# Extra TensorE transposes at four points of the schedule, and the head-norm squares and root moved one step later

A Trainium2 kernel in raw Bass, reviewed for correctness before it was run.

## The reference

~~~python
import jax, jax.numpy as jnp
from jax import lax
import numpy as np
import math
D_MODEL = 2048
BATCH = 1
SEQ = 256
DEPTH = 1
CHUNK = 64
HG_HEADS = 8
HG_DK = 128
HG_DV = 128
HG_WIDTH = HG_HEADS * HG_DV
AT_HEADS = 16
AT_DH = 64
AT_WIDTH = AT_HEADS * AT_DH
LEFT_CHUNKS = 8
BAND = (LEFT_CHUNKS + 1) * CHUNK
REL_CLIP = 256
N_REL = 2 * REL_CLIP + 1
D_FF = 4 * D_MODEL
N_BRANCH = 2
EPS = 1e-6
D_IN = 4 * HG_WIDTH + 3 * AT_WIDTH + N_BRANCH * D_MODEL
SPLIT_POINTS = (HG_WIDTH, 2 * HG_WIDTH, 3 * HG_WIDTH, 4 * HG_WIDTH,
                4 * HG_WIDTH + AT_WIDTH, 4 * HG_WIDTH + 2 * AT_WIDTH, 4 * HG_WIDTH + 3 * AT_WIDTH)
def rms_norm(x, w):
    xf = x.astype(jnp.float32)
    y = xf * lax.rsqrt(jnp.mean(xf * xf, axis=-1, keepdims=True) + EPS)
    return (y * w.astype(jnp.float32)).astype(x.dtype)
def hgrn2_scan(q, k, v, log_g):
    B, H, T, DK = q.shape
    DV = v.shape[-1]
    nc = T // CHUNK
    def to_chunks(a):
        return a.reshape(B, H, nc, CHUNK, a.shape[-1]).transpose(2, 0, 1, 3, 4)
    causal = jnp.tril(jnp.ones((CHUNK, CHUNK), dtype=bool))
    def step(S, inp):
        qc, kc, vc, gc = inp
        b = jnp.cumsum(gc, axis=2)
        o_inter = jnp.einsum('bhtk,bhkv->bhtv', qc * jnp.exp(b), S)
        diff = b[:, :, :, None, :] - b[:, :, None, :, :]
        decay = jnp.exp(jnp.where(causal[:, :, None], diff, -jnp.inf))
        scores = jnp.einsum('bhtk,bhtsk,bhsk->bhts', qc, decay, kc)
        o_intra = jnp.einsum('bhts,bhsv->bhtv', scores, vc)
        b_last = b[:, :, -1:, :]
        S_new = jnp.exp(b_last[:, :, 0, :])[..., None] * S + jnp.einsum(
            'bhsk,bhsv->bhkv', kc * jnp.exp(b_last - b), vc)
        return S_new, o_inter + o_intra
    S0 = jnp.zeros((B, H, DK, DV), jnp.float32)
    _, o = lax.scan(step, S0, (to_chunks(q), to_chunks(k), to_chunks(v), to_chunks(log_g)))
    return o.transpose(1, 2, 0, 3, 4).reshape(B, H, T, DV)
def chunk_band_attention(q, k, v, rel_bias):
    B, H, T, Dh = q.shape
    nc = T // CHUNK
    pad = LEFT_CHUNKS * CHUNK
    kp = jnp.pad(k, ((0, 0), (0, 0), (pad, 0), (0, 0)))
    vp = jnp.pad(v, ((0, 0), (0, 0), (pad, 0), (0, 0)))
    idx = (jnp.arange(nc) * CHUNK)[:, None] + jnp.arange(BAND)[None, :]
    kb = kp[:, :, idx, :]
    vb = vp[:, :, idx, :]
    qc = q.reshape(B, H, nc, CHUNK, Dh)
    valid = idx >= pad
    t = jnp.arange(CHUNK)
    j = jnp.arange(BAND)
    rel = t[:, None] + pad - j[None, :]
    rel_idx = jnp.clip(rel, -REL_CLIP, REL_CLIP) + REL_CLIP
    bias = rel_bias[:, rel_idx].astype(jnp.float32)
    s = jnp.einsum('bhnqd,bhnkd->bhnqk', qc, kb).astype(jnp.float32) * (Dh ** -0.5) + bias[:, None]
    s = jnp.where(valid[:, None, :], s, -jnp.inf)
    p = jax.nn.softmax(s, axis=-1).astype(v.dtype)
    o = jnp.einsum('bhnqk,bhnkd->bhnqd', p, vb)
    return o.reshape(B, H, T, Dh)
def mixer_block(u, w_in, lb, hg_norm_w, rel_bias, w_branch_a, w_branch_b, w_out):
    B, T, _ = u.shape
    z = u @ w_in
    hq, hf, hi, hg, aq, ak, av, gates = jnp.split(z, SPLIT_POINTS, axis=-1)
    def to_heads(a, h):
        return a.reshape(B, T, h, -1).transpose(0, 2, 1, 3)
    f = jax.nn.sigmoid(hf.astype(jnp.float32))
    g = lb + (1.0 - lb) * f
    log_g = jnp.log(g)
    kk = 1.0 - g
    q = jax.nn.silu(hq.astype(jnp.float32)) * (HG_DK ** -0.5)
    o = hgrn2_scan(to_heads(q, HG_HEADS), to_heads(kk, HG_HEADS),
                   to_heads(hi.astype(jnp.float32), HG_HEADS), to_heads(log_g, HG_HEADS))
    o = o.transpose(0, 2, 1, 3)
    o = rms_norm(o, hg_norm_w) * jax.nn.silu(hg.reshape(B, T, HG_HEADS, HG_DV).astype(jnp.float32))
    y_a = o.reshape(B, T, HG_WIDTH).astype(u.dtype)
    ya = chunk_band_attention(to_heads(aq, AT_HEADS), to_heads(ak, AT_HEADS),
                              to_heads(av, AT_HEADS), rel_bias)
    y_b = ya.transpose(0, 2, 1, 3).reshape(B, T, AT_WIDTH)
    gate_a, gate_b = jnp.split(jax.nn.sigmoid(gates), 2, axis=-1)
    merged = gate_a * (y_a @ w_branch_a) + gate_b * (y_b @ w_branch_b)
    return merged @ w_out
def first_inputs(seed: int = 0) -> dict:
    key = jax.random.key(seed)
    ks = jax.random.split(key, 13)
    f32 = jnp.float32
    x = jax.random.normal(ks[0], (BATCH, SEQ, D_MODEL), f32)
    w_in = jax.random.normal(ks[1], (DEPTH, D_MODEL, D_IN), f32) * D_MODEL ** -0.5
    lb_logits = jax.random.normal(ks[2], (DEPTH + 1, HG_WIDTH), f32)
    hg_norm_w = 1.0 + 0.02 * jax.random.normal(ks[3], (DEPTH, HG_DV), f32)
    rel_bias = 0.1 * jax.random.normal(ks[4], (DEPTH, AT_HEADS, N_REL), f32)
    w_branch_a = jax.random.normal(ks[5], (DEPTH, HG_WIDTH, D_MODEL), f32) * HG_WIDTH ** -0.5
    w_branch_b = jax.random.normal(ks[6], (DEPTH, AT_WIDTH, D_MODEL), f32) * AT_WIDTH ** -0.5
    w_out = jax.random.normal(ks[7], (DEPTH, D_MODEL, D_MODEL), f32) * D_MODEL ** -0.5
    norm_mix_w = 1.0 + 0.02 * jax.random.normal(ks[8], (DEPTH, D_MODEL), f32)
    norm_mlp_w = 1.0 + 0.02 * jax.random.normal(ks[9], (DEPTH, D_MODEL), f32)
    w_up = jax.random.normal(ks[10], (DEPTH, D_MODEL, D_FF), f32) * D_MODEL ** -0.5
    w_down = jax.random.normal(ks[11], (DEPTH, D_FF, D_MODEL), f32) * D_FF ** -0.5
    norm_final_w = 1.0 + 0.02 * jax.random.normal(ks[12], (D_MODEL,), f32)
    return {"x": x, "w_in": w_in, "lb_logits": lb_logits, "hg_norm_w": hg_norm_w,
            "rel_bias": rel_bias, "w_branch_a": w_branch_a, "w_branch_b": w_branch_b,
            "w_out": w_out, "norm_mix_w": norm_mix_w, "norm_mlp_w": norm_mlp_w,
            "w_up": w_up, "w_down": w_down, "norm_final_w": norm_final_w}
def first_block(x, w_in, lb_logits, hg_norm_w, rel_bias, w_branch_a, w_branch_b, w_out,
              norm_mix_w, norm_mlp_w, w_up, w_down, norm_final_w):
    lb_all = jnp.cumsum(jax.nn.softmax(lb_logits.astype(jnp.float32), axis=0), axis=0)
    h = x
    for l in range(DEPTH):
        h = h + mixer_block(rms_norm(h, norm_mix_w[l]), w_in[l], lb_all[l], hg_norm_w[l],
                            rel_bias[l], w_branch_a[l], w_branch_b[l], w_out[l])
        u = rms_norm(h, norm_mlp_w[l])
        h = h + jnp.square(jax.nn.relu(u @ w_up[l])) @ w_down[l]
    return rms_norm(h, norm_final_w)
N_META = 16
GRID_W = 64
Q_BLOCK = 128
HEAD_DIM = 128
MIX_WIDTH = D_MODEL
A_WIDTH = MIX_WIDTH // 2
A_HEADS = A_WIDTH // HEAD_DIM
A_KV_HEADS = 2
A_GROUP = A_HEADS // A_KV_HEADS
B_WIDTH = MIX_WIDTH - A_WIDTH
B_V_DIM = HEAD_DIM
B_QK_DIM = HEAD_DIM // 2
B_HEADS = B_WIDTH // B_V_DIM
ROPE_THETA = 10000.0
NORM_EPS = 1e-6
A_Q_COLS = A_HEADS * HEAD_DIM
A_KV_COLS = A_KV_HEADS * HEAD_DIM
A_GATE_COLS = A_WIDTH
B_QK_COLS = B_HEADS * 2 * B_QK_DIM
B_V_COLS = B_HEADS * B_V_DIM
B_GATE_COLS = B_WIDTH
IN_PROJ_SIZES = (A_Q_COLS, A_KV_COLS, A_KV_COLS, A_GATE_COLS,
                 B_QK_COLS, B_QK_COLS, B_V_COLS, B_GATE_COLS)
IN_PROJ_WIDTH = sum(IN_PROJ_SIZES)
SPLIT_POINTS_2 = tuple(int(c) for c in np.cumsum(IN_PROJ_SIZES)[:-1])
def rmsnorm(x, g):
    xf = x.astype(jnp.float32)
    r = lax.rsqrt(jnp.mean(xf * xf, axis=-1, keepdims=True) + NORM_EPS)
    return (xf * r * g.astype(jnp.float32)).astype(x.dtype)
def alibi_slopes(n_heads):
    return 2.0 ** (-8.0 * (jnp.arange(n_heads, dtype=jnp.float32) + 1.0) / n_heads)
def axial_angles(grid_pos):
    axis_dim = HEAD_DIM // 2
    inv_freq = ROPE_THETA ** (-jnp.arange(0, axis_dim, 2, dtype=jnp.float32) / axis_dim)
    return grid_pos.astype(jnp.float32)[:, None] * inv_freq[None, :]
def rope_half(x, ang):
    x1, x2 = jnp.split(x, 2, axis=-1)
    c, s = jnp.cos(ang), jnp.sin(ang)
    return jnp.concatenate([x1 * c - x2 * s, x2 * c + x1 * s], axis=-1)
def axial_rope(x, ang_row, ang_col):
    xf = x.astype(jnp.float32)
    xr, xc = jnp.split(xf, 2, axis=-1)
    return jnp.concatenate([rope_half(xr, ang_row), rope_half(xc, ang_col)], axis=-1).astype(x.dtype)
def sweep_query_blocks(attend, qs, qpos):
    meta_out = attend(tuple(q[..., :N_META, :] for q in qs), qpos[:N_META])
    n_real = qpos.shape[0] - N_META
    n_blk = n_real // Q_BLOCK
    def to_blocks(a):
        a = a[..., N_META:, :]
        a = a.reshape(a.shape[:-2] + (n_blk, Q_BLOCK, a.shape[-1]))
        return jnp.moveaxis(a, -3, 0)
    blk_q = tuple(to_blocks(q) for q in qs)
    blk_pos = qpos[N_META:].reshape(n_blk, Q_BLOCK)
    out = lax.map(lambda args: attend(args[0], args[1]), (blk_q, blk_pos))
    out = jnp.moveaxis(out, 0, -3)
    out = out.reshape(out.shape[:-3] + (n_real, out.shape[-1]))
    return jnp.concatenate([meta_out, out], axis=-2)
def heads_first(t, n_heads, d):
    b, l, _ = t.shape
    return t.reshape(b, l, n_heads, d).transpose(0, 2, 1, 3)
def gqa_axial_mixer(qa, ka, va, q_g, k_g, ang_row, ang_col, pos):
    b, l, _ = qa.shape
    q = axial_rope(rmsnorm(heads_first(qa, A_HEADS, HEAD_DIM), q_g), ang_row, ang_col)
    k = axial_rope(rmsnorm(heads_first(ka, A_KV_HEADS, HEAD_DIM), k_g), ang_row, ang_col)
    v = heads_first(va, A_KV_HEADS, HEAD_DIM)
    q = q.reshape(b, A_KV_HEADS, A_GROUP, l, HEAD_DIM)
    scale = 1.0 / math.sqrt(HEAD_DIM)
    def attend(qs, qpos):
        s = jnp.einsum('bkgqd,bksd->bkgqs', qs[0], k).astype(jnp.float32) * scale
        p = jax.nn.softmax(s, axis=-1)
        return jnp.einsum('bkgqs,bksd->bkgqd', p.astype(v.dtype), v)
    o = sweep_query_blocks(attend, (q,), pos)
    return o.transpose(0, 3, 1, 2, 4).reshape(b, l, A_WIDTH)
def diff_attn_mixer(qb, kb, vb, lq1, lk1, lq2, lk2, sub_g, lambda_init, pos):
    b, l, _ = qb.shape
    q = qb.reshape(b, l, B_HEADS, 2, B_QK_DIM).transpose(0, 2, 3, 1, 4)
    k = kb.reshape(b, l, B_HEADS, 2, B_QK_DIM).transpose(0, 2, 3, 1, 4)
    q1, q2 = q[:, :, 0], q[:, :, 1]
    k1, k2 = k[:, :, 0], k[:, :, 1]
    v = heads_first(vb, B_HEADS, B_V_DIM)
    lam = (jnp.exp(jnp.sum(lq1.astype(jnp.float32) * lk1.astype(jnp.float32)))
           - jnp.exp(jnp.sum(lq2.astype(jnp.float32) * lk2.astype(jnp.float32)))
           + lambda_init)
    slopes = alibi_slopes(B_HEADS)
    kpos = pos.astype(jnp.float32)
    scale = 1.0 / math.sqrt(B_QK_DIM)
    def attend(qs, qpos):
        dist = jnp.abs(qpos.astype(jnp.float32)[:, None] - kpos[None, :])
        bias = -slopes[:, None, None] * dist[None]
        s1 = jnp.einsum('bhqd,bhkd->bhqk', qs[0], k1).astype(jnp.float32) * scale + bias
        s2 = jnp.einsum('bhqd,bhkd->bhqk', qs[1], k2).astype(jnp.float32) * scale + bias
        a = jax.nn.softmax(s1, axis=-1) - lam * jax.nn.softmax(s2, axis=-1)
        return jnp.einsum('bhqk,bhkd->bhqd', a.astype(v.dtype), v)
    o = sweep_query_blocks(attend, (q1, q2), pos)
    o = rmsnorm(o, sub_g) * (1.0 - lambda_init)
    return o.transpose(0, 2, 1, 3).reshape(b, l, B_WIDTH)
def second_inputs(seed: int = 0) -> dict:
    key = jax.random.key(seed)
    ks = jax.random.split(key, 13)
    f32 = jnp.float32
    return {
        "x": jax.random.normal(ks[0], (BATCH, SEQ, D_MODEL), f32),
        "meta_tokens": jax.random.normal(ks[1], (N_META, D_MODEL), f32),
        "pre_norm_g": 1.0 + 0.02 * jax.random.normal(ks[2], (DEPTH, D_MODEL), f32),
        "w_in": jax.random.normal(ks[3], (DEPTH, D_MODEL, IN_PROJ_WIDTH), f32) * D_MODEL ** -0.5,
        "q_norm_g": 1.0 + 0.02 * jax.random.normal(ks[4], (DEPTH, HEAD_DIM), f32),
        "k_norm_g": 1.0 + 0.02 * jax.random.normal(ks[5], (DEPTH, HEAD_DIM), f32),
        "lambda_q1": 0.1 * jax.random.normal(ks[6], (DEPTH, B_QK_DIM), f32),
        "lambda_k1": 0.1 * jax.random.normal(ks[7], (DEPTH, B_QK_DIM), f32),
        "lambda_q2": 0.1 * jax.random.normal(ks[8], (DEPTH, B_QK_DIM), f32),
        "lambda_k2": 0.1 * jax.random.normal(ks[9], (DEPTH, B_QK_DIM), f32),
        "subln_g": 1.0 + 0.02 * jax.random.normal(ks[10], (DEPTH, B_V_DIM), f32),
        "w_out": jax.random.normal(ks[11], (DEPTH, MIX_WIDTH, D_MODEL), f32) * MIX_WIDTH ** -0.5,
        "post_norm_g": 1.0 + 0.02 * jax.random.normal(ks[12], (DEPTH, D_MODEL), f32),
    }
def second_block(x, meta_tokens, pre_norm_g, w_in, q_norm_g, k_norm_g, lambda_q1, lambda_k1,
              lambda_q2, lambda_k2, subln_g, w_out, post_norm_g):
    b, n_real, _ = x.shape
    meta = jnp.broadcast_to(meta_tokens.astype(x.dtype)[None], (b, N_META, D_MODEL))
    h = jnp.concatenate([meta, x], axis=1)
    seq_len = N_META + n_real
    pos = jnp.arange(seq_len, dtype=jnp.int32)
    rows = n_real // GRID_W
    grid_row = jnp.concatenate([jnp.zeros((N_META,), jnp.int32),
                                jnp.repeat(jnp.arange(rows, dtype=jnp.int32), GRID_W)])
    grid_col = jnp.concatenate([jnp.zeros((N_META,), jnp.int32),
                                jnp.tile(jnp.arange(GRID_W, dtype=jnp.int32), rows)])
    ang_row = axial_angles(grid_row)
    ang_col = axial_angles(grid_col)
    for layer in range(DEPTH):
        lambda_init = 0.8 - 0.6 * math.exp(-0.3 * layer)
        hn = rmsnorm(h, pre_norm_g[layer])
        proj = jnp.einsum('bld,dc->blc', hn, w_in[layer])
        qa, ka, va, ga, qb, kb, vb, gb = jnp.split(proj, SPLIT_POINTS_2, axis=-1)
        ya = gqa_axial_mixer(qa, ka, va, q_norm_g[layer], k_norm_g[layer],
                             ang_row, ang_col, pos) * jax.nn.silu(ga)
        yb = diff_attn_mixer(qb, kb, vb, lambda_q1[layer], lambda_k1[layer], lambda_q2[layer],
                             lambda_k2[layer], subln_g[layer], lambda_init, pos) * jax.nn.silu(gb)
        y = jnp.einsum('blc,cd->bld', jnp.concatenate([ya, yb], axis=-1), w_out[layer])
        h = h + rmsnorm(y, post_norm_g[layer])
    return h[:, N_META:, :]
def setup_inputs(seed=0):
    out = dict(first_inputs(seed))
    for name, value in second_inputs(seed + 1).items():
        if name != "x":
            out[name + "_2"] = value
    return out
def reference(
    x, w_in, lb_logits, hg_norm_w, rel_bias, w_branch_a, w_branch_b, w_out, norm_mix_w,
    norm_mlp_w, w_up, w_down, norm_final_w, meta_tokens_2, pre_norm_g_2, w_in_2, q_norm_g_2,
    k_norm_g_2, lambda_q1_2, lambda_k1_2, lambda_q2_2, lambda_k2_2, subln_g_2, w_out_2,
    post_norm_g_2,
):
    x = first_block(
        x, w_in, lb_logits, hg_norm_w, rel_bias, w_branch_a, w_branch_b, w_out, norm_mix_w,
        norm_mlp_w, w_up, w_down, norm_final_w,
    )
    return second_block(
        x, meta_tokens_2, pre_norm_g_2, w_in_2, q_norm_g_2, k_norm_g_2, lambda_q1_2,
        lambda_k1_2, lambda_q2_2, lambda_k2_2, subln_g_2, w_out_2, post_norm_g_2,
    )
_drawn_inputs = setup_inputs
def setup_inputs(seed=0):
    import zlib
    import numpy as np
    out = dict(_drawn_inputs(seed))
    spreads = {}
    factors = {'hg_norm_w': 6.973,
     'rel_bias': 6.157,
     'norm_mix_w': 4.584,
     'norm_mlp_w': 2.704,
     'q_norm_g_2': 8.0,
     'k_norm_g_2': 8.0,
     'lambda_q1_2': 3.106,
     'subln_g_2': 4.403,
     'post_norm_g_2': 3.845}
    for name, (base, spread) in spreads.items():
        noise = np.random.default_rng([zlib.crc32(name.encode()), seed]).standard_normal(out[name].shape)
        drawn = base * np.exp(spread * noise) if base else spread * noise
        out[name] = __import__('jax').numpy.asarray(drawn.astype(out[name].dtype))
    for name, factor in factors.items():
        out[name] = (out[name] * factor).astype(out[name].dtype)
    return out
~~~

## The kernel before

This version passed the check below.

Parts that the change does not touch are left out, as marked.

~~~python
import math
from contextlib import ExitStack
import numpy as np
import concourse.bass as bass
from concourse import mybir
ACT = mybir.ActivationFunctionType
ALU = mybir.AluOpType
AX = mybir.AxisListType
F32 = mybir.dt.float32
F32R = mybir.dt.float32r
P = 128
D = 2048
T = 256
NT = T // P
META = 16
TM = T + META
KT = D // P
HG = 8
AH = 16
DH = 64
N_REL = 513
REL_CLIP = 256
H2 = 8
KV2 = 2
EPS = 1e-6
MASKED = -1e30
CW = 512
CK = 2
NC = KT // CK
SLOTS = 4
X_PLACE = 48
ARENA_PLACE = 16
LEAD = 4
C_IN = 0
G_IN = 22
C_BR = C_IN + G_IN * NC
C_OUT = C_BR + 4 * NC
C_FF = C_OUT + 4 * NC
QUARTERS = 4
# ... lines 40 to 42 left out
ROPE_SETS = (0, 1, 0)
OUT_COLS = (((0, 1024), (1024, 2048)), ((0, 1024), (1024, 1536), (1536, 2048)))
C_OUT2 = C_IN2 + G_IN2 * NC
C_END = C_OUT2 + 4 * NC
SETS_BEFORE_2 = (G_IN + 8 + 4 + 32) // 2
LEVELS = 9
G_LEVEL = 5
G_HGOUT = G_LEVEL + LEVELS
G_ATT = 16
J_B = 6
B_UNITS = H2 * NT
UNITS = 2 * B_UNITS
POS_B = 1
POS_BN = 22
POS_BT = 26
POS_A = (31, *range(33, 40), *range(41, 48), 49)
LAMBDA_INIT = 0.8 - 0.6 * math.exp(-0.3 * 0)
N_CONST = 8
N_VEC = 8
VEC_ROWS = 68
Z_STEP = {g: n for n, g in enumerate([0, 1, 2, 3, 6, 7])}
N_E1 = len(Z_STEP)
def unit_at(pos):
    if POS_B <= pos < POS_B + B_UNITS:
        return pos - POS_B
    if pos in POS_A:
        return B_UNITS + POS_A.index(pos)
    return None
def program(nc, x, w_in, lb_logits, hg_norm_w, rel_bias, w_branch_a, w_branch_b, w_out, norm_mix_w,
# ... lines 72 to 74 left out
    with ExitStack() as ctx:
        def sb(name, shape, dt=F32):
            return ctx.enter_context(nc.sbuf_tensor(name, shape, dt))
        def sem(name):
            return ctx.enter_context(nc.semaphore(name))
# ... lines 80 to 88 left out
        mhi, mlo = [v[:, KT * T:KT * TM].rearrange("p (k m) -> p k m", k=KT) for v in x_flat]
        ident = sb("ident", [P, P])
        ones = sb("ones", [P, P])
        vecs = sb("vecs", [P, VEC_ROWS])
# ... lines 93 to 99 left out
        with ExitStack() as tmp:
            x0_lo = tmp.enter_context(nc.sbuf_tensor("x0_lo", [P, T], F32R))
# ... lines 102 to 109 left out
        rinv = sb("rinv", [P, 4, 2])
        b_sums = sb("b_sums", [P, 4, B_UNITS])
        rs_b, ss_b, rn_b = [b_sums[:, i, :] for i in range(3)]
        cos_t = sb("cos_t", [P, TM])
# ... lines 114 to 116 left out
        ps = ctx.enter_context(nc.psum_tensor("ps", [P, 8, 512], F32))
        def at(name, kib, shape, dt=F32):
            with ExitStack() as tmp:
                if kib:
                    tmp.enter_context(nc.sbuf_tensor(name + "_pad", [P, int(kib * 256)], F32))
                return tmp.enter_context(nc.sbuf_tensor(name, shape, dt))
# ... lines 123 to 134 left out
        ak = at("ak", 40, [P, HG, T])
        av = at("av", 48, [P, NT, AH * DH])
        g_even = at("g_even", 56, [P, HG * T])
        g_odd = at("g_odd", 64, [P, HG * T // 2])
        cross = at("cross", 56, [P, HG, P])
        acc = at("acc", 68, [P, HG * NT, P])
        pairs = at("pairs", 76, [P, HG, P])
        masked = at("masked", 80, [P, HG, P])
# ... lines 143 to 156 left out
        rel_a = at("rel_a", 96, [P, 2, 2, P])
        prob = at("prob", 108, [P, 3, 3 * P])
        prob_t = at("prob_t", 112.5, [P, 2, 3 * P])
        part_a = at("part_a", 88, [P, 4, T])
# ... lines 161 to 170 left out
        fin_w = at("fin_w", 80, [P, D])
        kb = at("kb", 0, [P, H2, TM])
        qb = at("qb", 8.5, [P, H2, T])
        v_nat = at("v_nat", 17, [P, 10, NT, P])
# ... lines 175 to 180 left out
        oa = at("oa", 60.0625, [P, H2, T])
        o_nat = at("o_nat", 60.0625, [P, B_UNITS, P])
        ob = at("ob", 68.0625, [P, H2, T])
        pt2 = at("pt2", 76.5, [P, 2, 3 * P])
# ... lines 185 to 225 left out
        hg_s, hg_m, hg_acc, hg_q, hg_k, hg_g = [sem(n) for n in ("hg_s", "hg_m", "hg_acc", "hg_q", "hg_k", "hg_g")]
        hg_o, hg_os, hg_o2, hg_ss, hg_sd, hg_rs, hg_t, hg_y, hg_hi, ya_ready = [sem(n) for n in (
            "hg_o", "hg_os", "hg_o2", "hg_ss", "hg_sd", "hg_rs", "hg_t", "hg_y", "hg_hi", "ya_ready")]
        at_s, at_nm, at_exp, at_p, at_t, at_pt, at_pv, at_hi, at_y = [sem(n) for n in (
            "at_s", "at_nm", "at_exp", "at_p", "at_t", "at_pt", "at_pv", "at_hi", "at_y")]
# ... lines 231 to 252 left out
        def spread(a, *dims):
            return bass.AP(a.tensor, a.offset, [list(a.ap[0])] + [list(d) for d in dims])
        def row_all(w, n):
            return bass.AP(w.tensor, w.offset, [[0, P], [1, n]])
        def set_of(j):
            return j % 2
# ... lines 259 to 280 left out
        def _(sp):
            def chunk(c0, k, src):
# ... lines 283 to 285 left out
                sp.dma_start(raw[:, k % SLOTS], src).then_inc(raw_in[k % SLOTS], 16)
            def rows(w, k, cols):
                return w[:, CK * k:CK * k + CK, cols]
            sp.dma_start(ident[:], identity).then_inc(ident_in, 16)
            sp.dma_start(mix_rows[:], norm_mix_w[0].rearrange("(k p) -> k p", p=P)).then_inc(mix_in, 16)
            for c in range(4):
                cols = slice(c * CW, (c + 1) * CW)
                sp.dma_start(x_nat[:, :, cols], x[0, :, cols].rearrange("(t p) d -> p t d", p=P)).then_inc(x_in[c], 16)
                if c == 0:
                    first = rows(w_in_t, 0, slice(0, CW))
                    sp.dma_start(raw[:, 0, 0], first[:, 0]).then_inc(half_in, 16)
                    sp.dma_start(raw[:, 0, 1], first[:, 1]).then_inc(raw_in[0], 16)
                else:
                    chunk(C_IN, c, rows(w_in_t, c, slice(0, CW)))
            for k in range(4, NC):
                chunk(C_IN, k, rows(w_in_t, k, slice(0, CW)))
            with sp.Fori(1, G_IN) as g:
                for k in range(NC):
                    chunk(C_IN + NC * g, k, rows(w_in_t, k, bass.ds(g * CW, CW)))
            sp.wait_ge(at_s, AH)
            sp.dma_start(h[:], x[0].rearrange("(t p) d -> p t d", p=P)).then_inc(h_in, 16)
            with sp.Fori(0, 4) as n:
                for k in range(NC):
                    w = w_a_t if k < NC // 2 else w_b_t
                    chunk(C_BR + NC * n, k, rows(w, k % (NC // 2), bass.ds(n * CW, CW)))
            with sp.Fori(0, 4) as n:
                for k in range(NC):
                    chunk(C_OUT + NC * n, k, rows(w_out_t, k, bass.ds(n * CW, CW)))
            with sp.Fori(0, QUARTERS) as q:
                with sp.Fori(0, 4) as n:
                    for k in range(NC):
                        chunk(C_FF + 8 * NC * q + NC * n, k, rows(w_up_t, k, bass.ds(q * D + n * CW, CW)))
                with sp.Fori(0, 4) as n:
                    for k in range(NC):
                        chunk(C_FF + 8 * NC * q + 4 * NC + NC * n, k,
                              w_down_t[:, bass.ds(q * KT + CK * k, CK), bass.ds(n * CW, CW)])
            for j, col in enumerate(IN2_COLS):
                for k in range(NC):
                    chunk(C_IN2 + NC * j, k, rows(w_in2_t, k, slice(col, col + CW)))
            with sp.Fori(0, 4) as n:
                for k in range(NC):
                    chunk(C_OUT2 + NC * n, k, rows(w_out2_t, (k + NC // 2) % NC, bass.ds(n * CW, CW)))
            i = 0
            for t in range(NT):
# ... lines 330 to 333 left out
            sp.wait_ge(stored, 16 * i)
        @block.tensor
        def _(pe):
            mm = nc.tensor.matmul
            def chunk_t(c0, k, kt0, xh, xl, outs, n, first, last, shared=True):
                first_chunk = isinstance(c0, int) and c0 + k == C_IN
# ... lines 340 to 365 left out
            def blocks(s):
                return [pset(s)[:, b, :] for b in range(4)]
            def turn_group(b, n, freed):
                pe.wait_ge(set_free[n % 2], freed)
                if n >= 2:
                    pe.wait_ge(x_ready, KT * b + 4 * n - 4)
                for i in range(4):
                    kt = 4 * n + i
                    for t in range(NT):
                        ins = nc.tensor.transpose(turned(n, i)[:, t * P:(t + 1) * P],
                                                  h[:, t, kt * P:(kt + 1) * P], ident[:])
                    if i % 2 == 1:
                        ins.then_inc(n_tr, 1)
            def turn_start(c):
                pe.wait_ge(x_in[c], 16)
                if c >= 2:
                    pe.wait_ge(x_ready, 4 * c - 4)
                for kt in range(4 * c, 4 * c + 4):
                    for t in range(NT):
                        o = (kt % 2) * T + t * P
                        ins = nc.tensor.transpose(ps[:, 4 + (kt % 8) // 2, o:o + P],
                                                  x_nat[:, t, kt * P:(kt + 1) * P], ident[:])
                    if kt % 2 == 1:
                        ins.then_inc(n_tr, 1)
            def turn_meta():
                pe.wait_ge(m_un, 1)
                for kt in range(KT):
                    ins = nc.tensor.transpose(ps[:, 7, kt * META:(kt + 1) * META],
                                              meta_nat[:, kt * P:(kt + 1) * P], ident[0:META, 0:META])
                ins.then_inc(m_tr, 1)
            pe.wait_ge(ident_in, 16)
            pe.wait_ge(mix_in, 16)
            nc.tensor.transpose(ps[:, 3, 0:KT], mix_rows[:], ident[0:KT, 0:KT]).then_inc(mix_t, 1)
            def warm(n):
                for i in range(n):
                    nc.tensor.transpose(ps[:, 2, 0:P], ident[:], ident[:])
            def turn_vectors():
                pe.wait_ge(vec_in, 16 * N_VEC)
                pe.wait_ge(mix_ready, 1)
                nc.tensor.transpose(ps[:, 3, 0:VEC_ROWS], stage[:], ident[0:VEC_ROWS, 0:VEC_ROWS]).then_inc(vec_t, 1)
            def row_scale():
                pe.wait_ge(m_diag, NT)
                pe.wait_ge(x_ready, 12)
                for t in range(NT):
                    ins = mm(ps[:, 4, t * P:(t + 1) * P], ones[:], diag_m[:, t, :], start=True, stop=True)
                ins.then_inc(m_row, 1)
            def level_scores(level):
                pe.wait_ge(hg_m, 2 * level) if level else None
                if level:
                    pe.wait_ge(hg_q, level)
                if 1 <= level < LEVELS - 1:
                    pe.wait_ge(hg_kb, level)
                if level == LEVELS - 1:
                    pe.wait_ge(hg_k, level - 1)
                if level == 0:
                    for i in range(HG * NT):
                        hd, toks = i // NT, slice((i % NT) * P, (i % NT + 1) * P)
                        ins = mm(misc[:, i // 4, (i % 4) * P:(i % 4 + 1) * P], kr[:, hd, toks],
                                 qp[:, hd, (1 - i % NT) * P:(2 - i % NT) * P], start=True, stop=True)
                elif level < LEVELS - 1:
                    hb = 2 ** (level - 1)
                    both_tiles = [2 * hb, P // (2 * hb)], [P + hb, 2], [1, hb]
                    for hd in range(HG):
                        ins = mm(misc[:, hd // 4, (hd % 4) * P:(hd % 4 + 1) * P],
                                 k_both[:, hd, :], spread(qp[:, hd, 0:1], *both_tiles),
                                 start=True, stop=True)
                else:
# ... lines 433 to 436 left out
            def hg_output():
                pe.wait_ge(hg_acc, 2 * (LEVELS - 3) + 2)
                pe.wait_ge(hg_m, 2 * LEVELS)
                for hd in range(HG):
                    cols = slice(hd * P, (hd + 1) * P)
                    o = (hd % 2) * T
                    mm(misc[:, hd // 2, o:o + P], v_hg[:, 0, cols], acc[:, NT * hd, :],
                       start=True, stop=True)
                    mm(misc[:, hd // 2, o + P:o + T], v_hg[:, 1, cols], acc[:, NT * hd + 1, :],
                       start=True, stop=False)
                    ins = mm(misc[:, hd // 2, o + P:o + T], v_hg[:, 0, cols], cross[:, hd, :],
# ... lines 448 to 455 left out
            def att_scores(u):
                if u == 0:
                    pe.wait_ge(hg_sd, 4)
                else:
                    pe.wait_ge(at_nm, u)
# ... lines 461 to 464 left out
            def att_turn(u):
# ... lines 466 to 468 left out
                for i in range(3):
                    ins = nc.tensor.transpose(ps[:, 5, i * P:(i + 1) * P],
                                              prob[:, u % 3, i * P:(i + 1) * P], ident[:])
                ins.then_inc(at_t, 1)
            def att_values(u):
# ... lines 474 to 478 left out
                mm(o[:, 0:T], av[:, 0, cols], prob_t[:, u % 2, 0:T], start=True, stop=True)
                mm(o[:, P:T], av[:, 1, cols], prob_t[:, u % 2, T:T + P],
                   start=False, stop=True, skip_group_check=True).then_inc(at_pv, 1)
            for g in range(G_IN):
                c0, s = C_IN + NC * g, g % 2
                if g >= 2:
                    pe.wait_ge(set_free[s], g // 2)
                if g == G_LEVEL:
                    pe.wait_ge(meta_ready, 1)
                natural = g in (4, 5, 12, 13)
                for k in range(NC):
                    if g == 0:
                        if k == 0:
                            warm(11)
                            turn_start(0)
                            warm(9)
                        if k < 3:
                            turn_start(k + 1)
                        if k == 3:
                            turn_vectors()
                        if k == 6:
                            row_scale()
                        pe.wait_ge(x_ready, CK * (k + 1))
                    if natural:
                        chunk_n(c0, k, CK * k, uhi, ulo, s, k == 0, k == NC - 1)
                    else:
                        chunk_t(c0, k, CK * k, uhi, ulo, blocks(s), T, k == 0, k == NC - 1)
                    if k == 0 and g == 2:
                        turn_meta()
                    if k == 1 and G_LEVEL <= g < G_HGOUT:
                        level_scores(g - G_LEVEL)
                    if k == 1 and g == G_HGOUT:
                        hg_output()
                    if k == 6 and g == G_HGOUT:
                        hg_squares()
                    slot, odd = divmod(NC * (g - G_ATT) + k, 2)
                    if g >= G_ATT and not odd and slot < AH + 3:
                        if slot >= 3:
                            att_values(slot - 3)
                        if 2 <= slot < AH + 2:
                            att_turn(slot - 2)
                        if slot < AH:
                            att_scores(slot)
            pe.wait_ge(ya_ready, 4)
            with pe.Fori(0, 4) as n:
                c0 = C_BR + NC * n
                for s, (yh, yl) in enumerate(((ya_hi, ya_lo), (yb_hi, yb_lo))):
                    pe.wait_ge(set_free[s], G_IN // 2 + n)
                    if s == 1:
                        pe.wait_ge(at_y, AH // 2)
                    for k in range(NC // 2):
                        chunk_t(c0, NC // 2 * s + k, CK * k, yh, yl, blocks(s), T, k == 0, k == NC // 2 - 1)
            for n in range(4):
                pe.wait_ge(set_free[n % 2], G_IN // 2 + 4 + n // 2)
                for k in range(NC):
                    if n == 0:
                        pe.wait_ge(br_ready, k // 2 + 1)
                    if n >= 1 and k == 2:
                        turn_group(1, n - 1, out_free[n - 1])
                    chunk_n(C_OUT + NC * n, k, CK * k, uhi, ulo, n % 2, k == 0, k == NC - 1)
            def quarter(q, first=False, last=False):
                c0 = C_FF + 8 * NC * q
                for g in range(4):
                    pe.wait_ge(set_free[g % 2], G_IN // 2 + 6 + 4 * q + g // 2)
                    for k in range(NC):
                        if first and g == 0:
                            if k == 2:
                                turn_group(1, 3, out_free[3])
                            pe.wait_ge(x_ready, KT + CK * (k + 1))
                        chunk_t(c0 + NC * g, k, CK * k, x2hi, x2lo, blocks(g % 2), T, k == 0, k == NC - 1)
                for g in range(4):
                    pe.wait_ge(set_free[g % 2], G_IN // 2 + 8 + 4 * q + g // 2)
                    for k in range(NC):
                        pe.wait_ge(up_ready, 4 * q + k // 2 + 1)
                        uh, ul = (ya_hi, ya_lo) if k < NC // 2 else (yb_hi, yb_lo)
                        if last and g >= 1 and k == 2:
                            turn_group(2, g - 1, down_free[g - 1])
# ... lines 556 to 558 left out
            def values_turn(b):
# ... lines 560 to 564 left out
                o = ps[:, 4 + b % 4, :]
                nc.tensor.transpose(o[:, 0:P], v_t[:, b, 0:P], ident[:])
                nc.tensor.transpose(o[:, P:T], v_t[:, b, P:T], ident[:])
                nc.tensor.transpose(o[0:META, T:T + P], v_t[:, b, T:TM], ident[:]).then_inc(vt_t[b % 2], 1)
            def rope_squares(n, s):
                pe.wait_ge(nr_ev, 2 * n + 1)
# ... lines 571 to 585 left out
            def scores(u):
                hd, t = divmod(u % B_UNITS, NT)
                if u == 0:
                    for i in range(2):
                        pe.wait_ge(vt_c[i], 5)
                if u < B_UNITS:
                    if hd in (0, H2 // 2) and t == 0:
                        jq = 5 if hd == 0 else 6
# ... lines 594 to 596 left out
                    for i in range(2):
                        f = slice(DH * i, DH * i + DH)
                        ins = mm(ps[:, 4 + i, 0:TM], qb[f, hd, t * P:(t + 1) * P], kb[f, hd, :],
                                 start=True, stop=True)
                    ins.then_inc(u_s, 1)
                else:
                    if hd in (0, H2 // 2) and t == 0:
                        pe.wait_ge(nr_done, 2 + hd // (H2 // 2))
                    if u == B_UNITS:
                        pe.wait_ge(bn_copied[0], 1)
                        pe.wait_ge(bn_copied[1], 1)
                    if u >= B_UNITS + 2:
                        pe.wait_ge(u_exp, u - 1)
                    mm(ps[:, 4 + u % 2, 0:TM], qa[:, hd, t * P:(t + 1) * P], ka[:, hd // (H2 // KV2), :],
                       start=True, stop=True).then_inc(u_s, 1)
            def weights_turn(u):
                pe.wait_ge(u_p, u + 1)
                if u >= 1:
                    pe.wait_ge(u_pt, u)
                if u == B_UNITS:
                    pe.wait_ge(bn_copied[0], 2)
                    pe.wait_ge(bn_copied[1], 2)
                p = p2[:, u % 4].rearrange("p a c -> p (a c)")
                for i in range(3):
                    ins = nc.tensor.transpose(ps[:, 6, i * P:(i + 1) * P], p[:, i * P:(i + 1) * P], ident[:])
                ins.then_inc(u_t, 1)
            def values(u):
                pe.wait_ge(u_pt, u + 1)
                if u >= 1:
                    pe.wait_ge(u_o, u)
                hd = u % B_UNITS // NT
                vh = hd if u < B_UNITS else 8 + hd // (H2 // KV2)
                parts = (v_nat[:, vh, 0, :], v_nat[:, vh, 1, :], v_meta[:, vh, :])
                for i, v in enumerate(parts):
                    w = pt2[:, u % 2, i * P:(i + 1) * P]
                    l, r = (w, v) if u < B_UNITS else (v, w)
                    ins = mm(ps[:, 7, 0:P], l, r, start=i == 0, stop=i == 2)
                ins.then_inc(u_pv, 1)
            def b_turn(i):
                if i == 0:
                    pe.wait_ge(u_nm, B_UNITS)
                    pe.wait_ge(u_pt, B_UNITS)
                    pe.wait_ge(u_o, B_UNITS)
                pe.wait_ge(bn_n, i + 1)
                for u in range(8 * i, 8 * i + 8):
                    ins = nc.tensor.transpose(ps[:, 4 + u // 4, (u % 4) * P:(u % 4 + 1) * P], o_nat[:, u, :], ident[:])
                ins.then_inc(bn_t, 1)
            def side(pos):
                if unit_at(pos - 4) is not None:
                    values(unit_at(pos - 4))
                if unit_at(pos - 3) is not None:
                    weights_turn(unit_at(pos - 3))
                if unit_at(pos) is not None:
                    scores(unit_at(pos))
                if pos in (POS_BT, POS_BT + 1):
                    b_turn(pos - POS_BT)
            pe.wait_ge(c_in, 16 * N_CONST)
            pe.wait_ge(m_hi_placed, 1)
            pe.wait_ge(m_lo_placed, 1)
            for j in range(G_IN2):
                c0 = C_IN2 + NC * j
                kv = j < 5
                if kv:
                    pe.wait_ge(set_free[j % 2], SETS_BEFORE_2 + j // 2)
                    if j == 0:
                        pe.wait_ge(x_ready, 2 * KT + 12)
                    elif j == 1:
                        pe.wait_ge(r_ready, 1)
                    else:
                        pe.wait_ge(kvb_free[j % 2], j // 2)
                    outs = [ps[:, b + i, 0:TM] for b in kv_banks(j) for i in range(2)]
                else:
                    s = set_of(j)
                    pe.wait_ge(set_free[s], need2[j])
                    outs = blocks(s)
                for k in range(NC):
                    if j == 0:
                        if k == 2:
                            turn_group(2, 3, down_free[3])
                        pe.wait_ge(x_ready, 2 * KT + CK * (k + 1))
                        if k == NC - 1:
                            pe.wait_ge(r_diag, NT)
                            pe.wait_ge(x_ready, 3 * KT)
                            for t in range(NT):
                                ins = mm(ps[:, 6, t * P:(t + 1) * P], ones[:], diag[:, t, :], start=True, stop=True)
                            ins.then_inc(r_mm, 1)
                    if j == 5:
                        pe.wait_ge(hi_packed, CK * k + CK - 1)
                        pe.wait_ge(lo_packed, CK * k + CK)
                    xh, xl = (xhi, xlo) if kv else (uhi, None)
# ... lines 687 to 712 left out
        def _(act):
# ... lines 714 to 801 left out
            def hg_root(i):
                act.wait_ge(hg_ss, 1)
                f(rs_hg[:, 2 * i:2 * i + 2, :], misc[:, i, :].rearrange("p (x c) -> p x c", x=2), ACT.Ln,
                  bias=eps_t[:], scale=1.0 / P).then_inc(hg_sd, 1)
            def hg_inverse(i):
                v = rs_hg[:, 2 * i:2 * i + 2, :]
                act.wait_ge(hg_sd, i + 1)
                f(v, v, ACT.Exp, scale=-0.5).then_inc(hg_rs, 1)
            def hg_upper(i):
                act.wait_ge(hg_y, i + 1)
                f(ya_hi[:, 2 * i:2 * i + 2, :], o_hg[:, 2 * i:2 * i + 2, :], ACT.Copy).then_inc(hg_hi, 1)
            def att_exp(u):
                act.wait_ge(at_nm, u + 1)
                for t, cols in enumerate((slice(0, P), slice(P, 3 * P))):
                    f(prob[:, u % 3, cols], prob[:, u % 3, cols], ACT.Exp, bias=nm[:, u % 3, t:t + 1],
                      scale=-1.0, accum_out=rsum[:, u % 3, t:t + 1]).then_inc(at_exp, 1)
            def att_copy(u):
                act.wait_ge(at_t, u + 1)
                if u >= 2:
                    act.wait_ge(at_pv, u - 1)
                f(prob_t[:, u % 2, :], ps[:, 5, 0:3 * P], ACT.Copy).then_inc(at_pt, 1)
            def att_upper(j):
                act.wait_ge(at_pv, 2 * (j + 1))
                f(yb_hi[:, j, :], ps[:, 6 + j % 2, 0:T], ACT.Copy).then_inc(at_hi, 1)
            for g in range(G_IN):
                for k in range(NC):
                    split_hi(C_IN + NC * g, LEAD + k)
                    if g == 0 and k == 1:
                        act.wait_ge(n_sum, 1)
                        f(ss[:, 0:2], ss[:, 0:2], ACT.Sqrt, bias=eps_t[:], scale=1.0 / D).then_inc(n_sd, 1)
                    if g == 0 and k == 5:
                        act.wait_ge(vec_ready, 1)
                    if g == 1 and k == 2:
                        start_meta()
                    if g == 2 and k == 1:
                        act.wait_ge(m_w, 1)
                        f(mhi, meta_t[:], ACT.Copy).then_inc(m_hi, 1)
                    if G_LEVEL <= g < G_HGOUT - 2 and k == NC - 1:
                        k_gather(g - G_LEVEL + 1)
                    if g == G_HGOUT and 2 <= k <= 5:
                        hg_copy(k - 2)
                    if g == G_HGOUT and k == 7:
                        for i in range(4):
                            hg_root(i)
                    if g == G_HGOUT + 1 and k % 2 == 0:
                        hg_inverse(k // 2)
                    if g == G_HGOUT + 3 and k % 2 == 0:
                        hg_upper(k // 2)
                    slot, odd = divmod(NC * (g - G_ATT) + k, 2)
                    if g >= G_ATT and odd and slot < AH + 3:
                        if 2 <= slot < AH + 2:
                            att_copy(slot - 2)
                        if slot < AH:
                            att_exp(slot)
                        if slot >= 4 and slot % 2 == 0:
                            att_upper((slot - 4) // 2)
                evac_in(g)
            with act.Fori(0, 4) as n:
                for k in range(NC):
                    split_hi(C_BR + NC * n, LEAD + k)
                act.wait_ge(br_m, n + 1)
                f(uhi[:, bass.ds(4 * n, 4), :], both[:], ACT.Copy).then_inc(br_hi, 1)
            def h_squares(n, free, done, into):
                act.wait_ge(set_free[n % 2], free)
                for t in range(NT):
                    cols = slice(n * CW, (n + 1) * CW)
                    square(1, n, h[:, t, cols], (into, junk_b)[t][:, cols], t, done)
            def scaled_squares(n):
                act.wait_ge(f_w, n + 1)
                for t in range(NT):
                    cols = slice(n * CW, (n + 1) * CW)
                    square(2, n, h[:, t, cols], (junk3, junk3_b)[t][:, cols], t, n_ss)
            for n in range(4):
                for k in range(NC):
                    split_hi(C_OUT + NC * n, LEAD + k)
# ... lines 877 to 944 left out
            def unit_exp(u):
                act.wait_ge(u_nm, u + 1)
                if u < B_UNITS:
                    for i, total in enumerate((rs_b[:, u:u + 1], rsum[:, u % 4, 1:2])):
                        ins = f(p2[:, u % 4, i, :], p2[:, u % 4, i, :], ACT.Exp, bias=nm[:, u % 4, i:i + 1],
# ... lines 950 to 962 left out
            def side(pos):
                if unit_at(pos - 3) is not None:
                    unit_copy(unit_at(pos - 3))
                if unit_at(pos - 1) is not None:
                    unit_exp(unit_at(pos - 1))
                if 0 <= pos - 5 - POS_B < B_UNITS:
                    unit_squares(pos - 5 - POS_B)
                if pos == POS_BN + 1:
                    act.wait_ge(bn_ms, 1)
                    f(rn_b, rn_b, ACT.Ln, scale=1.0 / P).then_inc(bn_sd, 1)
                    act.wait_ge(bn_sd, 1)
                    f(rn_b, rn_b, ACT.Exp, scale=-0.5).then_inc(bn_sd, 1)
                if pos in (POS_BT + 1, POS_BT + 2):
                    i = pos - POS_BT - 1
                    act.wait_ge(bn_t, i + 1)
                    f(ob[:, 4 * i:4 * i + 2, :], ps[:, 4 + 2 * i, :].rearrange("p (x c) -> p x c", x=2),
# ... lines 979 to 1040 left out
        def _(dve):
# ... lines 1042 to 1084 left out
            def start_rows(k):
# ... lines 1086 to 1088 left out
                if k == 1:
# ... lines 1090 to 1092 left out
                    for t in range(NT):
                        ts(diag_m[:, t, :], ident[:], rstd[:, t:t + 1], None, ALU.mult).then_inc(m_diag, 1)
                if k == 3:
                    dve.wait_ge(vec_t, 1)
# ... lines 1097 to 1163 left out
            def level_mask(level, i):
# ... lines 1165 to 1171 left out
                if level == 0:
                    if i == 0:
                        dve.wait_ge(mask_in, 16)
                    tt(acc[:, 8 * i:8 * i + 8, :],
                       misc[:, 2 * i:2 * i + 2, :].rearrange("p b (x c) -> p (b x) c", x=4),
                       spread(masks[:, 0, :], [0, 8], [1, P]), ALU.mult).then_inc(hg_m, 1)
# ... lines 1178 to 1212 left out
            def att_bias(u):
# ... lines 1214 to 1219 left out
                for i, bias in enumerate((ra[:, ::-1], rb[:, 0:P], rb[:, P:T][:, ::-1])):
                    ins = stt(out=prob[:, u % 3, i * P:(i + 1) * P], in0=ps[:, 4, i * P:(i + 1) * P], scalar=-1.0,
                              in1=bias, op0=ALU.mult, op1=ALU.subtract)
                own(ins)
                own(nc.vector.tensor_reduce(nm[:, u % 3, 0:1], prob[:, u % 3, 0:P], AX.X, ALU.min))
                nc.vector.tensor_reduce(nm[:, u % 3, 1:2], prob[:, u % 3, P:3 * P], AX.X, ALU.min).then_inc(at_nm, 1)
            def att_inverse(u):
                dve.wait_ge(at_exp, 2 * (u + 1))
                own(nc.vector.reciprocal(rinv[:, u % 3, :], rsum[:, u % 3, :]))
                for t, cols in enumerate((slice(0, P), slice(P, 3 * P))):
                    ts(prob[:, u % 3, cols], prob[:, u % 3, cols], rinv[:, u % 3, t:t + 1], None,
                       ALU.mult).then_inc(at_p, 1)
            def att_lower(j):
                dve.wait_ge(at_hi, j + 1)
                tt(yb_lo[:, j, :], ps[:, 6 + j % 2, 0:T], yb_hi[:, j, :], ALU.subtract).then_inc(at_y, 1)
            for g in range(G_IN):
                for k in range(NC):
                    split_lo(C_IN + NC * g, LEAD + k)
                    if g == 0:
                        start_rows(k)
                    if G_LEVEL <= g < G_HGOUT:
                        level = g - G_LEVEL
                        if k in (2, 3):
# ... lines 1243 to 1324 left out
            def row_scales(k):
# ... lines 1326 to 1335 left out
                if k == 5:
# ... lines 1337 to 1339 left out
                    for t in range(NT):
                        ts(diag[:, t, :], ident[:], rstd[:, 6 + t:7 + t], None, ALU.mult).then_inc(r_diag, 1)
                if k == 6:
                    dve.wait_ge(r_mm, 1)
# ... lines 1344 to 1351 left out
            def rope_sin(n, s):
# ... lines 1353 to 1356 left out
                else:
                    tt(qrot[:, :, 0:T], pset(s), spread(sin_t[:], [0, 4], [1, T]), ALU.mult).then_inc(set_free[s], 1)
            def rows(n, w):
                return spread(row_s[:], [0, n], [1, w])
            def evac_in2(j):
                dve.wait_ge(pe_done, C_IN2 + NC * (j + 1))
                s = set_of(j)
                if j < 5:
# ... lines 1365 to 1367 left out
                    else:
                        dst, at_head = (kb, v_t)[j // 2], 4 * (j % 2)
                        first, second = dst[:, at_head:at_head + 2, :], dst[:, at_head + 2:at_head + 4, :]
                    tt(first, ps[:, near:near + 2, 0:TM], rows(2, TM), ALU.mult).then_inc(set_free[s], 1)
                    tt(second, ps[:, far:far + 2, 0:TM], rows(2, TM), ALU.mult).then_inc(kvb_free[s], 1)
                    return
                if j in (5, 6):
# ... lines 1375 to 1378 left out
                if j in (7, 8):
                    dve.wait_ge(nr_done, j - 6)
                    tt(qg[:, :, 0:T], pset(s), rows(4, T), ALU.mult).then_inc(nr_raw, 1)
                    return
                g = j - 9
                half = slice(4 * (g % 2), 4 * (g % 2) + 4)
                dst = (gb if g < 2 else ga)[:, half, :]
                tt(dst, pset(s), rows(4, T), ALU.mult).then_inc(g_raw, 1)
                dve.wait_ge(e_sig, N_E1 + g + 1)
                stt(out=dst, in0=pset(s), scalar=subg[:] if g < 2 else 1.0, in1=dst, op0=ALU.mult,
# ... lines 1389 to 1419 left out
            def b_norm(step):
                if step == 0:
                    dve.wait_ge(bn_ss, B_UNITS)
                    own(tt(rn_b, rs_b, rs_b, ALU.mult))
                    stt(out=rn_b, in0=rn_b, scalar=EPS * P, in1=ss_b[:], op0=ALU.mult,
# ... lines 1425 to 1507 left out
        def _(pool):
# ... lines 1509 to 1516 left out
            for row, src, n in vectors:
                load(stage[row:row + n, :], bass.AP(src.tensor, src.offset, [[P, n], [1, P]])).then_inc(vec_in, 16)
            small = [
                (lamv[:, 0], row_all(lambda_q1_2, DH)), (lamv[:, 1], row_all(lambda_k1_2, DH)),
# ... lines 1521 to 1639 left out
            for i in range(2):
                v, half = oa[:, 4 * i:4 * i + 4, :], slice(4 * i, 4 * i + 4)
                pool.wait_ge(u_o, B_UNITS + B_UNITS // 2 * (i + 1))
                pool.wait_ge(set_free[set_of(11 + i)], need2[11 + i] + 1)
                tt(v, v, ga[:, half, :], ALU.mult).then_inc(an_y, 1)
_NAMES = ("x", "w_in", "lb_logits", "hg_norm_w", "rel_bias", "w_branch_a", "w_branch_b", "w_out", "norm_mix_w",
# ... lines 1646 to 1678 left out
def kernel(**inputs):
# ... lines 1680 to 1688 left out
    for name, a in [*laid.items(), *constants.items(), *turned.items(), *last.items()]:
        a = np.ascontiguousarray(a)
        arrays[f"in_{name}_dram"] = a
        args.append(nc.dram_tensor(f"in_{name}_dram", a.shape, mybir.dt.from_np(a.dtype), kind="ExternalInput").ap())
    out = nc.dram_tensor("out_0_dram", (1, T, D), F32, kind="ExternalOutput").ap()
# ... lines 1694 to 1697 left out
~~~

## The change

The change adds `shift_phase`, three 128×128 transposes of data already in SBUF, written to a PSUM side bank whose contents nobody needs any more. They fill slack on TensorE after the recurrence norm, after the first attention, and twice in the second block around the differential heads. `hg_squares` moves from k = 6 to k = 7, and `hg_root` moves to the first chunk of the next group, so the engines meet later. No result reads the extra transposes, so the outputs should not change.

~~~diff
--- before.py
+++ after.py
@@ -395,8 +395,11 @@
                 ins.then_inc(m_tr, 1)
             pe.wait_ge(ident_in, 16)
             pe.wait_ge(mix_in, 16)
             nc.tensor.transpose(ps[:, 3, 0:KT], mix_rows[:], ident[0:KT, 0:KT]).then_inc(mix_t, 1)
+            def shift_phase(bank, rows):
+                for i in range(3):
+                    nc.tensor.transpose(ps[:, bank, i * P:(i + 1) * P], rows(i), ident[:])
             def warm(n):
                 for i in range(n):
                     nc.tensor.transpose(ps[:, 2, 0:P], ident[:], ident[:])
             def turn_vectors():
@@ -508,18 +511,23 @@
                     if k == 1 and G_LEVEL <= g < G_HGOUT:
                         level_scores(g - G_LEVEL)
                     if k == 1 and g == G_HGOUT:
                         hg_output()
-                    if k == 6 and g == G_HGOUT:
+                    if k == 7 and g == G_HGOUT:
                         hg_squares()
+                    if k == 2 and g == G_HGOUT + 1:
+                        pe.wait_ge(hg_sd, 4)
+                        shift_phase(4, lambda i: acc[:, i, :])
                     slot, odd = divmod(NC * (g - G_ATT) + k, 2)
                     if g >= G_ATT and not odd and slot < AH + 3:
                         if slot >= 3:
                             att_values(slot - 3)
                         if 2 <= slot < AH + 2:
                             att_turn(slot - 2)
                         if slot < AH:
                             att_scores(slot)
+                        if slot == AH + 2:
+                            shift_phase(5, lambda i: prob[:, 0, i * P:(i + 1) * P])
             pe.wait_ge(ya_ready, 4)
             with pe.Fori(0, 4) as n:
                 c0 = C_BR + NC * n
                 for s, (yh, yl) in enumerate(((ya_hi, ya_lo), (yb_hi, yb_lo))):
@@ -649,8 +657,10 @@
                 if unit_at(pos) is not None:
                     scores(unit_at(pos))
                 if pos in (POS_BT, POS_BT + 1):
                     b_turn(pos - POS_BT)
+                if pos in (POS_B + B_UNITS + 3, POS_BT + 3):
+                    shift_phase(6, lambda i: kb[:, 4 * (i % 2), 0:P])
             pe.wait_ge(c_in, 16 * N_CONST)
             pe.wait_ge(m_hi_placed, 1)
             pe.wait_ge(m_lo_placed, 1)
             for j in range(G_IN2):
@@ -839,9 +849,9 @@
                     if G_LEVEL <= g < G_HGOUT - 2 and k == NC - 1:
                         k_gather(g - G_LEVEL + 1)
                     if g == G_HGOUT and 2 <= k <= 5:
                         hg_copy(k - 2)
-                    if g == G_HGOUT and k == 7:
+                    if g == G_HGOUT + 1 and k == 0:
                         for i in range(4):
                             hg_root(i)
                     if g == G_HGOUT + 1 and k % 2 == 0:
                         hg_inverse(k // 2)
~~~

## The check

The check is the build for the chip, then a run in the instruction-level simulator with its race detector on. The run must end, and the outputs must be finite and agree with the reference within bounds. The ways it can end:

A. it passes
B. a data race: two accesses to the same memory (SBUF, PSUM or DRAM) that nothing orders, a PSUM bank conflict among them
C. a semaphore race: a wait that different increments can meet, or an increment or clear that is not ordered with a wait and can change what the wait sees
D. deadlock or hang: instructions wait on each other for ever, whether the build finds the cycle, the simulator stops, or the run times out
E. NaN or inf turns up in an output or on the way
F. wrong values: finite, but they differ from the reference by more than the check allows
G. a read of memory that was never written or still holds another tile's data, or an access out of bounds
H. the build refuses the kernel: no space, an operand or instruction that the hardware rules do not allow, or a check of the builder such as low-precision accumulation
I. the chip stops the program with an error

## The review, before the run

**Moved norm steps.** `hg_squares` now runs in PE group 14 at k = 7. `hg_root` runs on ACT in group 15 at k = 0, just before `hg_inverse(0)`, which keeps its place. `hg_sd` still ends at 4.

**New wait `pe.wait_ge(hg_sd, 4)`.** PE waits after its chunk g = 15, k = 2. ACT reaches `hg_root` after `split_hi(C_IN + NC * g, LEAD + 0)`, the split of chunk k = 4. With four slots that split needs at most PE's k = 0, which is done. No cycle found.

**`shift_phase(4, acc)`.** `hg_root` is the last reader of bank 4, and four `hg_sd` increments cover it. `att_scores(0)` uses the same wait for the same bank. PE already ordered itself behind the writers of `acc` in `hg_output` (`hg_acc`, `hg_m`). One residual doubt is whether an arena buffer in lines not shown (`o_hg`, `rs_hg`) lies over 68 to 69.5 KiB while DVE or ACT still rewrites it in group 15.

**`shift_phase(5, prob[:, 0])`.** At slot 18 (g = 20, k = 4) `att_values(15)` runs first. It reads `prob_t`, so it must wait for the sixteenth `at_pt`, and that is `att_copy(15)` reading bank 5. `prob[:, 0]` belongs to unit 15, which `att_turn(15)` already read. Later evacuations wait for PE chunks issued after these transposes.

**`shift_phase(6, kb)` at pos 20.** `POS_B + B_UNITS + 3` is 1 + 16 + 3 = 20. `side(20)` first runs `values(15)`, whose `pe.wait_ge(u_pt, u + 1)` is 16. That proves ACT has copied the last weights out of bank 6. Safe.

**`shift_phase(6, kb)` at pos 29.** `POS_BT + 3` is 29, and this is the place that deserves the least trust.
- Who writes bank 6: `b_turn(1)` at pos 27 handles u = 8..15 and writes `ps[:, 4 + u // 4]`, which is banks 6 and 7.
- Who reads it: ACT at pos `POS_BT + 2` = 28, with i = 1, reads `ps[:, 4 + 2 * i, :]`, which is bank 6, into `ob[:, 4:6]`.
- The guard elsewhere: the next real writer of bank 6, `weights_turn(B_UNITS)` at pos 34, waits `bn_copied[0]` and `bn_copied[1]` at 2.
- At pos 29 nothing else in `side` fires. `unit_at(25)`, `unit_at(26)` and `unit_at(29)` are all None, and 29 is not a `b_turn` position. No wait stands in front of the three transposes.
- Implied ordering: PE's chunk at pos 29 needs its weight split, but if the second block splits `LEAD` = 4 ahead as the first does, ACT made it at iteration 25. That says nothing about ACT's copy at 28.
- Rope: the waits for n = 2 probably fall in j = 9 as well. They would have to come from an ACT step after the copy at 28, and their placement is in lines not shown.

So PE overwrites columns 0 to 383 of bank 6 with nothing visible ordering it after ACT's read of the whole bank. It is a write after read, and also a concurrent access by two engines to one bank, which the PSUM page of the Trainium skill calls a collision. Friendly timing does not supply an ordering. If the overwrite landed first, `ob` would hold pieces of `kb`.

**Source `kb`.** Heads 0 and 4 are fully written before the B scores. If the gates reuse its place, their evacuation of j = 9 waits for `pe_done` past pos 31, after these reads.

**Shapes and accumulation.** All sources are 128×128 F32 with `ident`, and 384 columns fit a bank. No accumulation group is open in banks 4, 5 or 6 at these points. No semaphore gains an increment.

Chances: A 16%, B 76%, C 1%, D 2%, E 1%, F 2%, G 1%, H 1%, I 0%.

Forecast: B

## The result

The version failed with a data race.

~~~text
PsumBankConflict: PSUM bank conflict (core 0): PE WRITE(ps) and the earlier Activation READ(ps) both use PSUM bank 6, partitions 0-31, and nothing orders them: the earlier instruction is Activation instruction #914 and engine PE is only synchronized with Activation instructions through #909. Two engines may not access one 2048-byte PSUM bank within the same 32-partition quadrant at the same time, reads included and whether or not their bytes overlap (here partitions 0-127 on Activation and 0-127 on PE): the bank is one single-ported RAM per partition and the hardware does not arbitrate. On trn2 the NEFF runs to completion and NRT reports TRAINIUM_NC_ERROR_TYPE_PSUM_COLLISION (NRT_EXEC_COMPLETED_WITH_ERR, code 1004), a colliding read can return corrupted data and a colliding Activation or DVE write is mostly dropped; measured for every pairing of a PE write, an Activation read or write and a DVE read or write in one block, clean across quadrants and across banks. Order the two with a semaphore wait, or put them on different banks. (neuron-cc's scheduler fences such pairs, in a pass concourse does not run; Tile serializes the accesses to each PSUM bank.)
Prior Instruction I-17098 : ACT Activation wait:S[bn_t]>=2 out=[dt.float32@ob_set+1024:[[2048, 128], [1, 512]]] in=[dt.float32@ps_set+3072:[[4096, 128], [1, 512]], 0, 1, 0] func=ActivationFunctionType.Copy  update:S[bn_copied_act]++1
Current Instruction I-13440 :  PE Matmult out=[dt.float32@ps_set+3072:[[4096, 128], [1, 128]]] in=[dt.float32@ident_set:[[128, 128], [1, 128]], dt.float32@kb_set:[[2176, 128], [1, 128]]] start_tensor_calc=True stop_tensor_calc=True is_transpose=True tile_size=(128, 128) tile_position=(0, 0) 
~~~

## The repair

A later version passed the same check. Against the failing version:

~~~diff
--- before.py
+++ after.py
@@ -653,18 +653,21 @@
                 if unit_at(pos - 4) is not None:
                     values(unit_at(pos - 4))
                 if unit_at(pos - 3) is not None:
                     weights_turn(unit_at(pos - 3))
                 if unit_at(pos) is not None:
                     scores(unit_at(pos))
                 if pos in (POS_BT, POS_BT + 1):
                     b_turn(pos - POS_BT)
                 if pos in (POS_B + B_UNITS + 3, POS_BT + 3):
+                    if pos == POS_BT + 3:
+                        pe.wait_ge(bn_copied[0], 2)
+                        pe.wait_ge(bn_copied[1], 2)
                     shift_phase(6, lambda i: kb[:, 4 * (i % 2), 0:P])
             pe.wait_ge(c_in, 16 * N_CONST)
             pe.wait_ge(m_hi_placed, 1)
             pe.wait_ge(m_lo_placed, 1)
             for j in range(G_IN2):
                 c0 = C_IN2 + NC * j
                 kv = j < 5
                 if kv:
                     pe.wait_ge(set_free[j % 2], SETS_BEFORE_2 + j // 2)
~~~

## Why

**The fault.** The lines at fault are in PE's `side`: `if pos in (POS_B + B_UNITS + 3, POS_BT + 3):` followed by `shift_phase(6, lambda i: kb[:, 4 * (i % 2), 0:P])`. With `POS_BT = 26`, the second position is 29, and no wait in `side` stands in front of the transposes there.

**Which accesses the message names.**
- The earlier one is ACT's copy out of `ps_set+3072`, 512 elements long. Since 3072 = 6 × 512, that is the whole of bank 6.
- It writes `ob_set+1024`, and 1024 = 4 × 256, so it is `ob[:, 4:6]`, the i = 1 copy at `POS_BT + 2` = 28. It waits for `bn_t` to reach 2 and adds one to `bn_copied_act`.
- The later one is a PE transpose with `kb_set` at offset 0 as its source. It writes 128 columns from `ps_set+3072`, which is i = 0 of `shift_phase(6, ...)`.

It must be the call at 29, not the one at 20. The ACT copy needs two `bn_t` increments, and `b_turn` makes them at 26 and 27, after position 20 in PE's program.

**Order of events.** At 27, `b_turn(1)` writes units 8 to 15 into banks 6 and 7 and raises `bn_t` to 2. That lets ACT read bank 6. PE goes on to 29. There `unit_at(25)`, `unit_at(26)` and `unit_at(29)` are all None, so `values`, `weights_turn` and `scores` do not run and bring no wait.

The tool puts the ACT read at #914 and finds PE synchronized with ACT only through #909. So the read is not ordered before the PE write. Columns 0 to 127 also overlap the 512 being read, so this is a true write after read as well as two engines in one bank.

The next writer of bank 6 in the lines shown already carried the needed guard: `weights_turn` waits for both `bn_copied` at 2 when `u == B_UNITS`. The added writer came ahead of it without one.

**The repair.** Under `if pos == POS_BT + 3:` PE waits for `bn_copied[0]` and `bn_copied[1]` at 2. The message shows the i = 1 copy adding one to `bn_copied_act`, and the same statement makes the i = 0 copy, so unless a line left out raises it too, the ACT semaphore reaches 2 when the i = 1 copy, the bank 6 reader, has completed. This is a cure: the three transposes now come after the read that conflicted. It does not close a cycle in the version that passed. The `bn_t` increments that the copy needs come from positions 26 and 27, before PE's new wait.

The other semaphore of the pair is not the one in the message. ACT's visible copies use banks 4 and 6, so the other presumably covers banks 5 and 7. Its increments are in lines left out, and a repair with the ACT wait alone was not run.

Position 20 keeps no wait of its own and passes. `values(15)` runs first there and waits for `u_pt` at 16. The repair leaves the calls on banks 4 and 5 and the moved `hg_squares` and `hg_root` untouched, and the later version passes with them.

**Not settled.** Which wait gave PE its knowledge of ACT #909 is not visible. The message reports the conflict and no values, so it does not show whether any value in `ob` would have been wrong.

## On a chip

It could do harm on a chip: the Trainium skill's PSUM page says two engines in one bank and quadrant at once raise `PSUM_COLLISION` (status 1004), and colliding readers mostly get wrong data. The tool message gives the same status and says that a colliding read can return corrupted data. If the transposes landed before the ACT copy had read, `ob` would also take pieces of `kb`, as the code shows. Whether the two really meet in time was not run on a chip.

## The review in hindsight

The review was right, and named the exact pair before the run. The step that decided it was to list what `side` executes at 29 (`unit_at(25)`, `unit_at(26)` and `unit_at(29)` are all None) and conclude "No wait stands in front of the three transposes."

It set that against the guard in `weights_turn`, which waits for `bn_copied` at 2 before the same bank is written again. It also separated the two uses of one line: position 20 is covered by `values(15)` and its `u_pt` wait, position 29 is not.

It left open whether a rope wait in lines not shown might order the pair. The tool's #909 against #914 answers that: whatever waits PE had taken did not reach the copy. No real flaw shows.

## What to carry to other kernels

When a write whose result nobody needs is added to a PSUM bank, treat it as a real writer: find the last access to that bank, read or write, on every other engine and the semaphore that proves it is done, and check that later accesses are ordered after the new write. If a later writer of the bank already waits for that semaphore, a writer placed ahead of it needs the same wait or another ordering that covers the same access. Where one line fires at several positions, prove each position separately, because the neighbouring steps that supply a wait at one may not run at another.
